# A change to a kernel

A Trainium2 kernel in Tile. Each change is traced through the code before it is run; then its result is given, and at the end why.

## The inputs

From the reference program:

~~~python
D_MODEL = 1024
BATCH = 1
SEQ = 1024
DEPTH = 2
HEAD_DIM = 64
POOL_WIDTH = D_MODEL // 4
POOL_WINDOWS = (2, 4, 8, 16)
N_POOL_GROUPS = len(POOL_WINDOWS)
POOL_GC = POOL_WIDTH // N_POOL_GROUPS
ATTN_WIDTH = D_MODEL - POOL_WIDTH
N_ATTN_HEADS = ATTN_WIDTH // HEAD_DIM
DIL_PATTERNS = ((128, 1), (512, 4), (2048, 16))
HEADS_PER_PATTERN = N_ATTN_HEADS // len(DIL_PATTERNS)
ROT_DIM = HEAD_DIM // 4
ROPE_THETA = 500000.0
BLK = 128
D_FF = 4 * D_MODEL
PLE_DIM = 256
EPS = 1e-6
kernel_name = "hybrid_pool_dilated_attn_block"
_drawn_inputs = setup_inputs
def setup_inputs(seed: int = 0) -> dict:
    key = jax.random.key(seed)
    ks = jax.random.split(key, 16)
    f32 = jnp.float32
    n_in = POOL_WIDTH + 3 * ATTN_WIDTH
    return {
        "x": jax.random.normal(ks[0], (BATCH, SEQ, D_MODEL), f32),
        "p": jax.random.normal(ks[1], (DEPTH, BATCH, SEQ, PLE_DIM), f32),
        "positions": jnp.broadcast_to(jnp.arange(SEQ, dtype=jnp.int32), (BATCH, SEQ)),
        "norm1": 1.0 + 0.02 * jax.random.normal(ks[2], (DEPTH, D_MODEL), f32),
        "w_in": jax.random.normal(ks[3], (DEPTH, D_MODEL, n_in), f32) * D_MODEL ** -0.5,
        "pool_w": jax.random.normal(ks[4], (DEPTH, N_POOL_GROUPS, POOL_GC, POOL_GC), f32) * POOL_GC ** -0.5,
        "pool_scale": 1.0 + 0.02 * jax.random.normal(ks[5], (DEPTH, POOL_WIDTH), f32),
        "w_out": jax.random.normal(ks[6], (DEPTH, POOL_WIDTH + ATTN_WIDTH, D_MODEL), f32) * (POOL_WIDTH + ATTN_WIDTH) ** -0.5,
        "norm2": 1.0 + 0.02 * jax.random.normal(ks[7], (DEPTH, D_MODEL), f32),
        "w_up": jax.random.normal(ks[8], (DEPTH, D_MODEL, D_FF), f32) * D_MODEL ** -0.5,
        "w_down": jax.random.normal(ks[9], (DEPTH, D_FF, D_MODEL), f32) * D_FF ** -0.5,
        "norm3": 1.0 + 0.02 * jax.random.normal(ks[10], (DEPTH, D_MODEL), f32),
        "w_gate": jax.random.normal(ks[11], (DEPTH, D_MODEL, D_MODEL), f32) * D_MODEL ** -0.5,
        "w_ple": jax.random.normal(ks[12], (DEPTH, PLE_DIM, D_MODEL), f32) * PLE_DIM ** -0.5,
        "final_norm": 1.0 + 0.02 * jax.random.normal(ks[13], (D_MODEL,), f32),
    }
def setup_inputs(seed=0):
    import zlib
    import numpy as np
    out = dict(_drawn_inputs(seed))
    spreads = {}
    factors = {'norm1': 5.388,
     'pool_scale': 5.692,
     'norm3': 200.0,
     'final_norm': 20.915,
     'norm2': 8.0,
     'p': 4.846,
     'w_gate': 6.936,
     'w_ple': 4.843}
    for name, (base, spread) in spreads.items():
        noise = np.random.default_rng([zlib.crc32(name.encode()), seed]).standard_normal(out[name].shape)
        drawn = base * np.exp(spread * noise) if base else spread * noise
        out[name] = __import__('jax').numpy.asarray(drawn.astype(out[name].dtype))
    for name, factor in factors.items():
        out[name] = (out[name] * factor).astype(out[name].dtype)
    return out
~~~

## The kernel

This version passes the check below. Parts that the changes do not touch are left out, as marked.

~~~python
import heapq
import math
import numpy as np
import concourse.bass as bass
import concourse.tile as tile
from concourse import mybir
F32 = mybir.dt.float32
F32R = mybir.dt.float32r
I32 = mybir.dt.int32
AF = mybir.ActivationFunctionType
OP = mybir.AluOpType
S = 1024
D = 1024
NK = D // 128
DEPTH = 2
# ... lines 16 to 21 left out
C_ID = 0
C_MASK = (128, 384, 640)
C_INVF, C_SGN, C_ROT, C_NROT, C_INVW, C_CNT = 768, 769, 770, 771, 772, 774
C_ALL = 774 + 32
G_N1, G_N2, G_N3, G_FIN, G_PS, G_ALL = 0, 16, 32, 48, 56, 60
# ... lines 27 to 52 left out
class Clock:
    def __init__(self):
        self.now = 0.0
        self.heap = []
        self.n = 0
        self.waiting = set()
    def at(self, delay, fn):
        self.n += 1
        heapq.heappush(self.heap, (self.now + delay, self.n, fn))
    def tick(self, ns):
# ... lines 63 to 74 stand in the diff
    def until(self, done):
        while not done():
            heapq.heappop(self.heap)[2]()
def body(nc, tc, pools, A, out):
    sb, small, ps, dr = pools
    ck = Clock()
    def blk(name, dt=F32, shape=(128, 1024)):
        return sb.tile(list(shape), dt, name=name, tag="b")
    def bank(name, tag, shape=(128, 512)):
        return ps.tile(list(shape), F32, name=name, tag=tag)
    def f(t):
        return t.bitcast(F32)
    def hs(hf):
        return slice(hf * 512, hf * 512 + 512)
    cst = small.tile([128, C_ALL], F32, name="cst", bufs=1)
    ident = cst[:, C_ID:C_ID + 128]
    xt = [blk(f"x{t}") for t in range(8)]
    xr = A["x"].rearrange("b (j r) d -> r (b j) d", r=8)
# ... lines 93 to 99 stand in the diff
    for nm, off, n in (("norm1", G_N1, 16), ("norm2", G_N2, 16), ("norm3", G_N3, 16),
                       ("pool_scale", G_PS, 4)):
        nc.scalar.dma_start(out=grow[off:off + n], in_=A[nm].rearrange("l (k p) -> (l k) p", p=128))
    nc.scalar.dma_start(out=grow[G_FIN:G_FIN + 8],
                        in_=A["final_norm"].rearrange("(k p) -> k p", p=128))
# ... lines 105 to 111 stand in the diff
                i = self.loaded
                self.raw[i] = []
                for src, k0, nk, c0, ncol, gain in self.groups[i]:
                    t = blk(f"{self.name}r{i}", F32, (128, nk, ncol))
                    nc.sync.dma_start(out=t, in_=src[k0 * 128:(k0 + nk) * 128, c0:c0 + ncol]
# ... lines 117 to 139 stand in the diff
            self.begun = i + 1
# ... lines 141 to 162 stand in the diff
        wi, wo, wu, wd, wg = (A[n][L] for n in ("w_in", "w_out", "w_up", "w_down", "w_gate"))
        g1 = G_N1 + 8 * L
# ... lines 165 to 186 left out
    WP = Weights(pgroups, "wp")
# ... lines 188 to 193 left out
    gt = small.tile([128, G_ALL], F32, name="gt", bufs=1)
# ... lines 195 to 198 left out
    def cc(c):
        return cst[:, c:c + 1]
# ... lines 201 to 207 stand in the diff
        for hf in range(2):
            p = bank("posb", "s")
            nc.tensor.matmul(p, row, posf[:, hs(hf)], start=True, stop=True)
            nc.vector.tensor_scalar(ang[:, hs(hf)], p, cc(C_INVF), None, op0=OP.mult)
# ... lines 212 to 224 left out
        nc.scalar.activation(sn, ang, AF.Sin, scale=cc(C_SGN))
# ... lines 226 to 232 left out
    class Norm:
# ... lines 234 to 239 left out
        def add(self, src, hf):
            if self.sq is None:
                self.sq = blk(f"sq_{self.name}")
            if self.first[hf]:
                self.first[hf] = False
                nc.scalar.activation(self.sq[:, hs(hf)], src, AF.Square)
# ... lines 246 to 251 stand in the diff
            if p is None:
                p = bank(f"ss_{self.name}", "o")
# ... lines 254 to 265 stand in the diff
            nc.vector.tensor_scalar(q, q, -0.5, 1.5, op0=OP.mult, op1=OP.add)
            nc.vector.tensor_tensor(r, r, q, op=OP.mult)
            self.rt = r
        def bcast(self):
            self.bc = blk(f"rs_{self.name}")
            for hf in range(2):
                p = bank(f"rb_{self.name}{hf}", "e")
                for i in range(4):
# ... lines 274 to 279 stand in the diff
            for fn in self.pend:
                fn()
            self.pend = []
        def later(self, fn):
            if self.ready:
                fn()
            else:
                self.pend.append(fn)
# ... lines 288 to 309 stand in the diff
        return blk(name + "H", F32R), blk(name + "L", F32R)
    def products(p, w, rhs, cols, first=True, last=True):
        n = len(w)
        for i in range(n):
            (wh, wl), (h, l) = w[i], rhs[i]
            ck.need((id(h), cols.start // 512))
            nc.tensor.matmul(p, wh, h[:, cols], start=first and i == 0, stop=False)
            nc.tensor.matmul(p, wh, l[:, cols], start=False, stop=False)
            nc.tensor.matmul(p, wl, h[:, cols], start=False, stop=last and i == n - 1)
            ck.tick(650.0)
    def wk(w, ks, c0=0):
        h, l = w[0]
        return [(h[:, k, c0:c0 + 128], l[:, k, c0:c0 + 128]) for k in ks]
    norm = Norm("a0")
    hT = [pair(f"h0_{m}") for m in range(8)]
    rot = rotary()
    next(rot)
    ssq = small.tile([128, 8], F32, name="ssq", bufs=1)
    def x_sq(t):
        j = blk("xsq")
        nc.scalar.activation(j, xt[t], AF.Square, accum_out=ssq[:, t:t + 1])
    def x_turn(hf, m, tag):
        p = bank(f"xp{hf}{m}", tag)
# ... lines 333 to 347 stand in the diff
    ck.at(9500.0, lambda: tabs.extend(next(rot)))
    ck.at(9000.0, lambda: nc.scalar.dma_start(out=cst[:, 128:C_INVF], in_=A["consts"][:, 128:C_INVF]))
    def layer(L, hT, norm, tabs):
        last = L == DEPTH - 1
        st_d = dr.tile([2, S, 8], F32, name=f"st_d{L}")
        ml = [small.tile([128, 8, 8], F32, name=f"ml{g}_{L}", tag=f"ml{g}", bufs=1)
              for g in range(3)]
        mlp = [small.tile([128, 8, 8], F32, name=f"mlp{g}_{L}", tag=f"mlp{g}", bufs=1)
# ... lines 356 to 366 left out
        def scaled_tables():
            c, s = blk(f"c{L}"), blk(f"s{L}")
            nc.vector.tensor_tensor(c, tabs[0], norm.bc, op=OP.mult)
# ... lines 370 to 378 stand in the diff
            if g == 1:
                return t.rearrange("p (l b s a) -> p s l b a", l=4, b=2, s=2)[:, hf]
            return t[:, hs(hf)]
        def from_half(a, g):
            if g == 0:
                return a.rearrange("p (r n a) -> p r n a", r=4, n=8)
            if g == 1:
                return a.rearrange("p (l b a) -> p l b a", l=4, b=2)
            return a
        def rot_evac(p, dst, g, hf):
            t = blk("rot")
            a, b = t[:, :512], t[:, 512:]
# ... lines 391 to 400 stand in the diff
                norm.room()
                p = bank(f"in{L}", "mm")
                products(p, wk(w, range(8)), hT, hs(hf))
# ... lines 404 to 410 stand in the diff
                    for m in range(2):
                        if len(ws) <= m:
                            ws.append(W.next())
                        norm.room()
# ... lines 415 to 421 left out
        oT = {}
        vdone = set()
        def vok(g, n, p):
            return ((2, n) if g == 2 else (g, p, n // 4)) in vdone
        def in_v(g):
            vs = []
            for m in range(2):
                vt = blk(f"vt{g}{m}_{L}")
                v = blk(f"v{g}{m}_{L}", F32, (128, 8, 128))
                def evac(p, hf, vt=vt):
                    nc.vector.tensor_tensor(to_group(vt, g, hf), from_half(p, g),
                                            from_half(norm.bc[:, hs(hf)], g), op=OP.mult)
                in_tile(evac)
                vs.append(v)
                def turn(b, vt=vt, v=v, m=m):
                    p = bank(f"vp{g}_{L}", "e", (128, 4, 128))
# ... lines 438 to 554 stand in the diff
            r = slice(rows, 128)
            if d < 8:
                eng.tensor_tensor(dst[r, d * 128:], src[r, d * 128:], src[r, :1024 - d * 128], op=OP.add)
            w = dst[r, :d * 128].rearrange("p (r j) -> p r j", r=d)
# ... lines 559 to 562 left out
        sums = {}
# ... lines 564 to 576 left out
        def mix_out(m):
            u = us[m]
            y = blk(f"py{m}")
            for i in range(2):
                r = slice(64 * i, 64 * i + 64)
                s = sums[m][i]
                nc.vector.scalar_tensor_tensor(y[r], s[r], cst[r, C_INVW + m:C_INVW + m + 1], u[r],
                                               op0=OP.mult, op1=OP.subtract)
                def head(t):
                    return t[r].rearrange("p (r j) -> p r j", r=8)[:, :, 0:2]
                ct = cst[r, C_CNT + 16 * m:C_CNT + 16 * m + 16].rearrange("p (r j) -> p r j", r=8)
# ... lines 588 to 610 stand in the diff
            nc.vector.tensor_tensor(mx, mlp[0][:, :, 0:4], mlp[1][:, :, 0:4], op=OP.max)
# ... lines 612 to 618 stand in the diff
            nc.vector.tensor_tensor(dn, dn, lf[:, 2], op=OP.add)
# ... lines 620 to 644 stand in the diff
            for kk in range(8):
                h, l = hT[kk]
                wh, wl = (x[:, kk % 4] for x in w[kk // 4])
                nc.tensor.matmul(p, h[:, tc_], wh, start=kk == 0, stop=False)
                nc.tensor.matmul(p, l[:, tc_], wh, start=False, stop=False)
                nc.tensor.matmul(p, h[:, tc_], wl, start=False, stop=kk == 7)
# ... lines 651 to 699 stand in the diff
            ys = []
            for m in range(8):
                w = W.next()
                y = pair(f"y{m}")
                ys.append(y)
                for hf in range(2):
                    norm2.room()
                    p = bank(f"up{L}", "mm")
                    products(p, wk(w, range(8)), hg, hs(hf))
                    def evac(p=p, hf=hf, y=y):
# ... lines 710 to 722 stand in the diff
                    hg3.append(pair(f"g3_{m}_{L}"))
                for hf in range(2):
                    p = bank(f"dn{L}", "mm")
                    products(p, wk(w, range(8)), ys, hs(hf))
                    a = acc[m][:, hs(hf)]
                    nc.vector.tensor_tensor(a, a, p, op=OP.add)
# ... lines 729 to 761 stand in the diff
            for m in range(8):
                w = W.next()
# ... lines 764 to 773 left out
        nxt = Norm("fin")
        orow = out.rearrange("b (j r) d -> r (b j) d", r=8)
        def finish_tile(t, i):
            ot = blk("ot")
            for m in range(8):
                ck.need((id(acc[m]), t // 4))
            for q in range(2):
                p = bank("fp", "e")
# ... lines 782 to 787 stand in the diff
                    nc.scalar.activation(ot[:, hs(q)], p, AF.Copy, scale=nxt.rt[:, i:i + 1])
            nc.sync.dma_start(out=orow[t], in_=ot)
        for hf in range(2):
            for m in range(8):
                w = W.next()
                if m % 4 == 0:
                    wp = WP.next(prefetch=False)
                    if hf * 8 + m < 12:
                        WP.load_to(WP.i + 1)
                if m % 4 == 3:
# ... lines 798 to 810 stand in the diff
        src = A["p"][L].rearrange("b (j r) d -> (b j) r d", r=8)
        for a in range(2):
            nc.sync.dma_start(out=pr[a], in_=src[:, 4 * a:4 * a + 4])
        pT = [pair(f"p{m}_{L}") for m in range(2)]
        def turn():
            for hf in range(2):
                for m in range(2):
                    p = bank("pp", "e")
# ... lines 819 to 835 stand in the diff
    nc = bacc.Bacc("TRN2", target_bir_lowering=False, num_devices=1)
# ... lines 837 to 846 left out
    with tile.TileContext(nc) as tc:
        with tc.tile_pool(name="sb", bufs=NB) as sb, tc.tile_pool(name="small", bufs=6) as small, \
                tc.tile_pool(name="dr", bufs=1, space=bass.MemoryType.DRAM) as dr, \
                tc.tile_pool(name="ps", bufs=2, space=bass.MemoryType.PSUM) as ps, \
                tc.manual_schedule():
            class PS:
                def tile(self, shape, dt, name, tag):
                    return ps.tile(shape, dt, name=name, tag=tag, bufs={"mm": 3, "s": 2, "e": 2, "o": 1}[tag])
# ... lines 855 to 857 left out
~~~

## The check

Each version is built for the chip and then run in the instruction-level simulator with its race detector on. The run must end, and the outputs must be finite and agree with the reference within bounds. A version can fail by a data race, a semaphore race, a deadlock, NaN or inf, wrong values, a read of memory that it has not written, or a refusal by the build. The simulator fills memory that was never written with NaN and refuses most reads of bytes that still belong to an earlier tile. Tile gives a tile its slot at its first write; tiles of one tag take their slots in the order in which the code first writes them, while other ready work may be reordered; a deadlock over slots is found when the kernel is built.

## Change 1, to the kernel above

~~~diff
--- before.py
+++ after.py
@@ -63,12 +63,19 @@
         self.now += ns
         while self.heap and self.heap[0][0] <= self.now:
             heapq.heappop(self.heap)[2]()
-    def hold(self, delay, key, fn):
-        self.waiting.add(key)
-        def run():
-            fn()
-            self.waiting.discard(key)
-        self.at(delay, run)
+    def go(self, gen, key=None, delay=0.0):
+        if key is not None:
+            self.waiting.add(key)
+        def step():
+            d = next(gen, None)
+            if d is not None:
+                self.at(d, step)
+            elif key is not None:
+                self.waiting.discard(key)
+        if delay:
+            self.at(delay, step)
+        else:
+            step()
     def need(self, key):
         while key in self.waiting:
             heapq.heappop(self.heap)[2]()
@@ -93,7 +100,7 @@
     nc.sync.dma_start(out=cst[:, :128], in_=A["consts"][:, :128])
     for t in range(4):
         nc.sync.dma_start(out=xt[t], in_=xr[t])
-    pos_i = small.tile([1, S], I32, name="pos_i", bufs=1)
+    pos_i = blk("pos_i", I32)[0:1]
     nc.scalar.dma_start(out=pos_i, in_=A["positions"])
     nc.scalar.dma_start(out=cst[:, C_INVF:], in_=A["consts"][:, C_INVF:])
     grow = small.tile([G_ALL, 128], F32, name="grow", bufs=1)
@@ -105,7 +112,7 @@
     class Weights:
         def __init__(self, groups, name):
             self.groups, self.name = groups, name
-            self.raw, self.hl, self.todo = {}, {}, {}
+            self.raw, self.hl = {}, {}
             self.loaded = self.begun = self.i = 0
         def load_to(self, n):
             while self.loaded < min(n, len(self.groups)):
@@ -117,23 +124,27 @@
                                       .rearrange("(k p) c -> p k c", p=128))
                     self.raw[i].append(t)
                 self.loaded += 1
-        def ops(self, i):
+        def ops(self, i, gap):
             for j, (src, k0, nk, c0, ncol, gain) in enumerate(self.groups[i]):
                 raw = self.raw[i][j]
                 h, l = self.hl[i][j]
                 if gain is None:
                     nc.scalar.activation(h, raw, AF.Copy)
-                    yield
+                    yield 1300.0
                     nc.vector.tensor_tensor(l, raw, f(h), op=OP.subtract)
-                    yield
+                    yield gap
                     continue
+                def low(k):
+                    nc.vector.scalar_tensor_tensor(l[:, k], raw[:, k], gs[k], f(h[:, k]),
+                                                   op0=OP.mult, op1=OP.subtract)
+                gs = [gt[:, gain + k0 + k:gain + k0 + k + 1] for k in range(nk)]
                 for k in range(nk):
-                    g = gt[:, gain + k0 + k:gain + k0 + k + 1]
-                    nc.scalar.activation(h[:, k], raw[:, k], AF.Copy, scale=g)
-                    nc.vector.scalar_tensor_tensor(l[:, k], raw[:, k], g, f(h[:, k]),
-                                                   op0=OP.mult, op1=OP.subtract)
-                    yield
-        def begin(self, i, gap=900.0):
+                    nc.scalar.activation(h[:, k], raw[:, k], AF.Copy, scale=gs[k])
+                    if k:
+                        low(k - 1)
+                    yield gap
+                low(nk - 1)
+        def begin(self, i, gap=900.0, delay=0.0):
             if i >= len(self.groups) or i < self.begun:
                 return
             self.load_to(i + 1)
@@ -141,22 +152,17 @@
             self.hl[i] = [(blk(f"{self.name}h{i}", F32R, (128, nk, ncol)),
                            blk(f"{self.name}l{i}", F32R, (128, nk, ncol)))
                           for _, _, nk, _, ncol, _ in self.groups[i]]
-            it = self.todo[i] = self.ops(i)
-            def step():
-                if next(it, it) is not it:
-                    ck.at(gap, step)
-            step()
+            ck.go(self.ops(i, gap), (self.name, i), delay)
         def next(self, prefetch=True):
             i = self.i
             self.i += 1
             self.begin(i)
-            for _ in self.todo.pop(i):
-                pass
+            ck.need((self.name, i))
             self.raw.pop(i, None)
             self.hl.pop(i - 1, None)
             if prefetch:
                 self.load_to(i + 3)
-                self.begin(i + 1)
+                self.begin(i + 1, delay=600.0)
             return self.hl[i]
     groups, pgroups = [], []
     for L in range(DEPTH):
@@ -201,7 +207,7 @@
     def rotary():
         row = small.tile([1, 128], F32, name="row", bufs=1)
         nc.vector.memset(row, 1.0)
-        posf = small.tile([1, S], F32, name="posf", bufs=1)
+        posf = blk("posf")[0:1]
         nc.vector.tensor_copy(posf.rearrange("p (r j) -> p r j", r=8),
                               pos_i.rearrange("p (j r) -> p r j", r=8))
         ang = blk("ang")
@@ -246,6 +252,7 @@
                 return
             t = blk(f"sqt_{self.name}")
             nc.scalar.activation(t[:, :512], src, AF.Square)
+            yield 700.0
             nc.gpsimd.tensor_tensor(self.sq[:, hs(hf)], self.sq[:, hs(hf)], t[:, :512], op=OP.add)
         def compact(self, ts, p=None):
             n = len(ts)
@@ -254,12 +261,16 @@
                 for i, t in enumerate(ts):
                     nc.tensor.matmul(p[:, i:i + 1], self.sq[:, t * 128:t * 128 + 128], one,
                                      start=True, stop=True)
+                ck.now += 100.0 * n
+                yield 500.0
             v = small.tile([128, 8], F32, name=f"v_{self.name}", tag="nv", bufs=2)[:, :n]
             s = small.tile([128, 8], F32, name=f"s_{self.name}", tag="ns", bufs=2)[:, :n]
             r = small.tile([128, 8], F32, name=f"r_{self.name}", tag="nr", bufs=2)[:, :n]
             q = small.tile([128, 8], F32, name=f"q_{self.name}", tag="nq", bufs=2)[:, :n]
             nc.vector.tensor_scalar(v, p[:, :n], 1.0 / D, EPS, op0=OP.mult, op1=OP.add)
+            yield 300.0
             nc.scalar.activation(s, v, AF.Sqrt)
+            yield 1700.0
             nc.vector.reciprocal(r, s)
             nc.vector.tensor_tensor(q, r, r, op=OP.mult)
             nc.vector.tensor_tensor(q, q, v, op=OP.mult)
@@ -274,6 +285,8 @@
                     t = 4 * hf + i
                     nc.tensor.transpose(p[:, i * 128:i * 128 + 128],
                                         self.rt[:, t:t + 1].to_broadcast([128, 128]), ident)
+                ck.now += 430.0
+                yield 500.0
                 nc.scalar.activation(self.bc[:, hs(hf)], p, AF.Copy)
         def done(self):
             self.ready = True
@@ -288,22 +301,27 @@
         def room(self):
             if len(self.pend) >= 3:
                 ck.until(lambda: self.ready)
-        def start(self, d1, d2, after=None, sums=None):
-            ck.at(d1, lambda: self.compact(range(8), sums))
-            def fin():
-                self.bcast()
+        def start(self, delay, after=None, sums=None):
+            def chain():
+                yield from self.compact(range(8), sums)
+                yield 900.0
+                yield from self.bcast()
+                yield 700.0
                 if after:
                     after()
+                    yield 2500.0
                 self.done()
-            ck.at(d1 + d2, fin)
+            ck.go(chain(), delay=delay)
     def split(dst, src, hf, gain=None):
         h, l = dst
         s = hs(hf)
         if gain is None:
             nc.scalar.activation(h[:, s], src, AF.Copy)
+            yield 700.0
             nc.vector.tensor_tensor(l[:, s], src, f(h[:, s]), op=OP.subtract)
         else:
             nc.scalar.activation(h[:, s], src, AF.Copy, scale=gain)
+            yield 700.0
             nc.vector.scalar_tensor_tensor(l[:, s], src, gain, f(h[:, s]),
                                            op0=OP.mult, op1=OP.subtract)
     def pair(name):
@@ -333,15 +351,18 @@
         for i in range(4):
             nc.tensor.transpose(p[:, i * 128:i * 128 + 128],
                                 xt[4 * hf + i][:, m * 128:m * 128 + 128], ident)
-        split(hT[m], p, hf)
+        ck.now += 430.0
+        yield 500.0
+        yield from split(hT[m], p, hf)
     for t in range(4):
         x_sq(t)
     for m in range(8):
-        x_turn(0, m, ("mm", "s", "e")[m % 3])
+        for _ in x_turn(0, m, ("mm", "s", "e")[m % 3]):
+            pass
         if m == 3:
             W.begin(0, 300.0)
     for m in range(8):
-        ck.hold(800.0 + 900.0 * m, (id(hT[m][0]), 1), lambda m=m: x_turn(1, m, ("s", "e")[m % 2]))
+        ck.go(x_turn(1, m, ("s", "e")[m % 2]), (id(hT[m][0]), 1), 800.0 + 900.0 * m)
     for t in range(4, 8):
         ck.at(2000.0 + 1800.0 * (t - 4), lambda t=t: x_sq(t))
     tabs = []
@@ -370,9 +391,9 @@
             nc.vector.tensor_tensor(s, tabs[1], norm.bc, op=OP.mult)
             tb["c"], tb["s"] = c, s
         if L == 0:
-            norm.start(11000.0, 1500.0, scaled_tables, ssq)
+            norm.start(11000.0, scaled_tables, ssq)
         else:
-            norm.start(6500.0, 3500.0, scaled_tables)
+            norm.start(6000.0, scaled_tables)
         def to_group(t, g, hf):
             if g == 0:
                 return t.rearrange("p (n r a) -> p r n a", n=8, r=8)[:, 4 * hf:4 * hf + 4]
@@ -391,10 +412,10 @@
             nc.vector.stream_shuffle(a, p, SWAP)
             nc.vector.tensor_tensor(b, p, tb["c"][:, hs(hf)], op=OP.mult)
             nc.gpsimd.tensor_tensor(a, a, tb["s"][:, hs(hf)], op=OP.mult)
-            def add():
-                nc.vector.tensor_tensor(to_group(dst, g, hf), from_half(a, g), from_half(b, g),
-                                        op=OP.add)
-            ck.hold(2200.0, (id(dst), hf), add)
+            yield 2600.0
+            nc.vector.tensor_tensor(to_group(dst, g, hf), from_half(a, g), from_half(b, g), op=OP.add)
+        def go_rot(p, dst, g, hf):
+            ck.go(rot_evac(p, dst, g, hf), (id(dst), hf))
         def in_tile(evac):
             w = W.next()
             for hf in range(2):
@@ -404,7 +425,7 @@
                 norm.later(lambda p=p, hf=hf: evac(p, hf))
         def in_qk(name, g):
             ts = [blk(f"{name}{m}_{L}") for m in range(2)]
-            evs = [lambda p, hf, t=t: rot_evac(p, t, g, hf) for t in ts]
+            evs = [lambda p, hf, t=t: go_rot(p, t, g, hf) for t in ts]
             if L == 0 and name == "q0":
                 ws = [W.next()]
                 for hf in range(2):
@@ -438,117 +459,112 @@
                     for i in range(4):
                         n = 4 * b + i
                         nc.tensor.transpose(p[:, i], vt[:, n * 128:n * 128 + 128], ident)
+                    ck.now += 430.0
+                    yield 500.0
                     nc.scalar.activation(v[:, 4 * b:4 * b + 4], p, AF.Copy)
                     vdone.add((g, m, b))
-                ck.at(2500.0, lambda turn=turn: turn(0))
-                ck.at(3500.0, lambda turn=turn: turn(1))
+                ck.go(turn(0), delay=2000.0)
+                ck.go(turn(1), delay=3000.0)
             return vs
-        def unit(g, n, p, q, k, vget, o):
-            u = {}
+        stats = [0, 0, 0]
+        left = [8, 8, 8]
+        def stats_out(g, n):
+            if g == 2:
+                return
+            if g == 0:
+                dst = st_d[0].rearrange("(r n a) e -> n r a e", r=8, n=8)[n]
+            else:
+                dst = st_d[1].rearrange("(s x a) e -> x s a e", s=2, x=8)[n]
+            nc.gpsimd.dma_start(out=dst, in_=ml[g][:, n])
+            if n == 7:
+                nc.gpsimd.dma_start(out=mlp[g], in_=st_d[g].rearrange("(t c) e -> c t e", c=128))
+        def unit(g, n, ps_, q, k, vget, o, lag):
             two = (n > 0) if g == 0 else (n % 2 == 1) if g == 1 else False
             nb = 2 if two else 1
+            np_ = len(ps_)
             K = 128 * nb
-            mk = cst[:, C_MASK[g]:C_MASK[g] + 256] if g < 2 else cst[:, C_MASK[2]:C_MASK[2] + 128]
-            mk = mk[:, -K:] if g < 2 and nb == 2 else (mk[:, 128:256] if g < 2 else mk)
-            def a():
+            if g == 2:
+                mk = cst[:, C_MASK[2]:C_MASK[2] + 128]
+            else:
+                mk = cst[:, C_MASK[g] + 256 - K:C_MASK[g] + 256]
+            heads = [(i, hh, 2 * p + hh) for i, p in enumerate(ps_) for hh in range(2)]
+            for p in ps_:
                 for t in (q[p], k[p]):
                     for hf in range(2):
                         ck.need((id(t), hf))
-                sp = [bank(f"s{g}", "s", (128, 256)) for _ in range(2)]
-                k0 = (n - nb + 1) * 128
-                for hh in range(2):
-                    r = slice(64 * hh, 64 * hh + 64)
-                    nc.tensor.matmul(sp[hh][:, :K], q[p][r, n * 128:n * 128 + 128],
-                                     k[p][r, k0:k0 + K], start=True, stop=True)
-                sm = blk(f"sm{g}", F32, (128, 2, 256))
-                u["sm"] = sm
-                for hh in range(2):
-                    h = 2 * p + hh
-                    nc.vector.tensor_tensor_reduce(sm[:, hh, :K], sp[hh][:, :K], mk, 1.0, -3.0e38,
-                                                   OP.add, OP.max, ml[g][:, n, h:h + 1])
-                nm = small.tile([128, 2], F32, name="nm", tag="nm", bufs=6)
-                nc.vector.tensor_scalar(nm, ml[g][:, n, 2 * p:2 * p + 2], -0.125, None, op0=OP.mult)
-                for hh in range(2):
-                    h = 2 * p + hh
-                    nc.scalar.activation(sm[:, hh, :K], sm[:, hh, :K], AF.Exp, bias=nm[:, hh:hh + 1],
-                                         scale=0.125, accum_out=ml[g][:, n, 4 + h:5 + h])
-                ck.now += 218.0 * nb
-                stats[g] += 1
-                if g < 2 and p == 1:
-                    if g == 0:
-                        dst = st_d[0].rearrange("(r n a) e -> n r a e", r=8, n=8)[n]
-                    else:
-                        dst = st_d[1].rearrange("(s x a) e -> x s a e", s=2, x=8)[n]
-                    nc.gpsimd.dma_start(out=dst, in_=ml[g][:, n])
-                    if n == 7:
-                        nc.gpsimd.dma_start(out=mlp[g], in_=st_d[g].rearrange("(t c) e -> c t e", c=128))
-            def b():
-                ep = bank(f"e{g}", "e", (128, 4, 128))
-                for hh in range(2):
-                    for kb in range(nb):
-                        nc.tensor.transpose(ep[:, hh * nb + kb],
-                                            u["sm"][:, hh, kb * 128:kb * 128 + 128], ident)
-                if g == 2:
-                    if n % 4 == 0:
-                        ets[p] = blk("et2", F32, (128, 8, 128))
-                    et = ets[p][:, 2 * (n % 4):2 * (n % 4) + 2]
-                else:
-                    et = blk(f"et{g}", F32, (128, 4, 128))
-                u["et"] = et
-                if (2 * n + p) % 2:
-                    nc.vector.tensor_copy(et[:, :2 * nb], ep[:, :2 * nb])
-                else:
-                    nc.scalar.activation(et[:, :2 * nb], ep[:, :2 * nb], AF.Copy)
-                ck.now += 107.0 * 2 * nb
-            def c():
-                if not vok(g, n, p):
-                    ck.at(1000.0, c)
-                    return
-                op = bank(f"o{g}", "o", (128, 128))
-                for hh in range(2):
-                    for kb in range(nb):
-                        nc.tensor.matmul(op[64 * hh:64 * hh + 64], vget(n - nb + 1 + kb, 2 * p + hh),
-                                         u["et"][:, hh * nb + kb], start=kb == 0, stop=kb == nb - 1)
+            sp = [bank(f"s{g}", "s", (128, np_, K)) for _ in range(2)]
+            k0 = (n - nb + 1) * 128
+            for i, hh, h in heads:
+                r = slice(64 * hh, 64 * hh + 64)
+                p = ps_[i]
+                nc.tensor.matmul(sp[hh][:, i], q[p][r, n * 128:n * 128 + 128],
+                                 k[p][r, k0:k0 + K], start=True, stop=True)
+            ck.now += 218.0 * nb * np_
+            yield 350.0
+            sm = blk(f"sm{g}", F32, (128, np_, 2, K))
+            for i, hh, h in heads:
+                nc.vector.tensor_tensor_reduce(sm[:, i, hh], sp[hh][:, i], mk, 1.0, -3.0e38,
+                                               OP.add, OP.max, ml[g][:, n, h:h + 1])
+            nm = small.tile([128, 2 * np_], F32, name="nm", tag="nm", bufs=6)
+            h0 = 2 * ps_[0]
+            nc.vector.tensor_scalar(nm, ml[g][:, n, h0:h0 + 2 * np_], -0.125, None, op0=OP.mult)
+            yield 500.0 + 300.0 * nb * np_
+            for j, (i, hh, h) in enumerate(heads):
+                nc.scalar.activation(sm[:, i, hh], sm[:, i, hh], AF.Exp, bias=nm[:, j:j + 1],
+                                     scale=0.125, accum_out=ml[g][:, n, 4 + h:5 + h])
+            stats[g] += np_
+            yield 900.0 * np_ + 300.0
+            if ps_[-1] == 1:
+                stats_out(g, n)
+            ep = bank(f"e{g}", "e", (128, np_, 2, nb, 128))
+            for i, hh, h in heads:
+                for kb in range(nb):
+                    nc.tensor.transpose(ep[:, i, hh, kb], sm[:, i, hh, kb * 128:kb * 128 + 128], ident)
+            ck.now += 107.0 * 2 * nb * np_
+            yield 300.0
+            et = blk(f"et{g}", F32, (128, np_, 2, nb, 128))
+            if (n + ps_[0]) % 2:
+                nc.vector.tensor_copy(et, ep)
+            else:
+                nc.scalar.activation(et, ep, AF.Copy)
+            yield 900.0 + lag
+            while not all(vok(g, n, p) for p in ps_):
+                yield 500.0
+            op = bank(f"o{g}", "o", (128, np_, 128))
+            for i, hh, h in heads:
+                for kb in range(nb):
+                    nc.tensor.matmul(op[64 * hh:64 * hh + 64, i], vget(n - nb + 1 + kb, h),
+                                     et[:, i, hh, kb], start=kb == 0, stop=kb == nb - 1)
+            ck.now += 107.0 * 2 * nb * np_
+            yield 300.0
+            for i, p in enumerate(ps_):
                 if g == 0:
                     nc.scalar.activation(o[p].rearrange("p (r n a) -> p n r a", r=8, n=8)[:, n],
-                                         op.rearrange("p (r a) -> p r a", r=8), AF.Copy)
+                                         op[:, i].rearrange("p (r a) -> p r a", r=8), AF.Copy)
                 elif g == 1:
                     nc.scalar.activation(o[p].rearrange("p (s x a) -> p x s a", s=2, x=8)[:, n],
-                                         op.rearrange("p (s a) -> p s a", s=2), AF.Copy)
+                                         op[:, i].rearrange("p (s a) -> p s a", s=2), AF.Copy)
                 else:
-                    nc.scalar.activation(o[p][:, n * 128:n * 128 + 128], op, AF.Copy)
-                ck.now += 218.0 * nb
-                left[g] -= 1
-            return a, b, c
-        left = [16, 16, 16]
-        stats = [0, 0, 0]
-        ets = {}
-        c2 = {}
-        def attend(g, q, k, vget, base, gap, d1, d2):
+                    nc.scalar.activation(o[p][:, n * 128:n * 128 + 128], op[:, i], AF.Copy)
+        def attend(g, q, k, vget, base, gap, lag=0.0):
             o = [blk(f"o{g}{p}_{L}") for p in range(2)]
             oT[g] = o
             i = 0
             for n in range(8):
-                for p in range(2):
-                    a, b, c = unit(g, n, p, q, k, vget, o)
-                    ck.at(base + gap * i, a)
-                    ck.at(base + gap * i + d1, b)
-                    if g < 2:
-                        ck.at(base + gap * i + d1 + d2, c)
-                    else:
-                        c2[n, p] = c
+                for ps_ in (((0, 1),) if g == 2 else ((0,), (1,))):
+                    ck.go(unit(g, n, ps_, q, k, vget, o, lag), ("o", g, n, ps_[-1]), base + gap * i)
                     i += 1
         for g in range(2):
             q = in_qk(f"q{g}", g)
             k = in_qk(f"k{g}", g)
             v = in_v(g)
             attend(g, q, k, lambda n, h, v=v: v[h // 2][:, n, 64 * (h % 2):64 * (h % 2) + 64],
-                   5000.0, 3400.0, 5000.0, 3000.0)
+                   5000.0, 3400.0)
         q = in_qk("q2", 2)
         k = in_qk("k2", 2)
         v2 = [blk(f"v2{a}_{L}", F32, (128, 4, 256)) for a in range(2)]
         attend(2, q, k, lambda n, h: v2[n // 4][:, n % 4, 64 * h:64 * h + 64],
-               3000.0, 1350.0, 4000.0, 0.0)
+               3500.0, 2500.0)
         us = [blk(f"u{m}_{L}") for m in range(2)]
         cat = {}
         def shift(eng, dst, src, d, rows):
@@ -588,23 +604,33 @@
                 t = small.tile([128, 8, 2], F32, name="pt", tag="pt", bufs=2)
                 nc.vector.tensor_tensor(t[r], head(s), ct, op=OP.mult)
                 nc.vector.tensor_tensor(head(y), t[r], head(u), op=OP.subtract)
-            cat[m] = pair(f"cat{m}_{L}")
+                yield 1600.0
+            c = G_PS + 2 * L + m
             for hf in range(2):
                 p = bank(f"pm{m}", "e")
                 nc.tensor.matmul(p, pw[:, m], y[:, hs(hf)], start=True, stop=True)
-                c = G_PS + 2 * L + m
-                split(cat[m], p, hf, gt[:, c:c + 1])
-            ck.now += 1716.0
+                ck.now += 858.0
+                yield 400.0
+                yield from split(cat[m], p, hf, gt[:, c:c + 1])
         for m in range(2):
             def u_evac(p, hf, m=m):
                 nc.vector.tensor_tensor(us[m][:, hs(hf)], p, norm.bc[:, hs(hf)], op=OP.mult)
             in_tile(u_evac)
             mix_sums(m)
-        ck.at(4000.0, lambda: mix_out(0))
-        ck.at(15000.0, lambda: mix_out(1))
+            cat[m] = pair(f"cat{m}_{L}")
+            for hf in range(2):
+                ck.waiting.add((id(cat[m][0]), hf))
+        def mixed(m):
+            yield from mix_out(m)
+            for hf in range(2):
+                ck.waiting.discard((id(cat[m][0]), hf))
+        ck.go(mixed(0), delay=3000.0)
+        ck.go(mixed(1), delay=13000.0)
         jd = small.tile([128, 3, 8, 4], F32, name="jd", tag="jd", bufs=1)
         def joint():
-            ck.until(lambda: stats == [16, 16, 16])
+            while stats != [16, 16, 16]:
+                yield 500.0
+            yield 1500.0
             mx = small.tile([128, 8, 4], F32, name="jm", tag="jm", bufs=1)
             lf = small.tile([128, 3, 8, 4], F32, name="jl", tag="jl", bufs=1)
             dn = small.tile([128, 8, 4], F32, name="jn", tag="jn", bufs=1)
@@ -612,7 +638,9 @@
             nc.vector.tensor_tensor(mx, mx, mlp[2][:, :, 0:4], op=OP.max)
             for g in range(3):
                 nc.vector.tensor_tensor(jd[:, g], mlp[g][:, :, 0:4], mx, op=OP.subtract)
+            yield 900.0
             nc.scalar.activation(jd, jd, AF.Exp, scale=0.125)
+            yield 400.0
             for g in range(3):
                 nc.vector.tensor_tensor(lf[:, g], mlp[g][:, :, 4:8], jd[:, g], op=OP.mult)
             nc.vector.tensor_tensor(dn, lf[:, 0], lf[:, 1], op=OP.add)
@@ -620,25 +648,35 @@
             nc.vector.reciprocal(dn, dn)
             for g in range(3):
                 nc.vector.tensor_tensor(jd[:, g], jd[:, g], dn, op=OP.mult)
-        def weigh(g, p):
+        def weigh(g, p, hf):
+            ck.need("joint")
             i = 2 * g + p
-            cat[2 + i] = pair(f"cat{2 + i}_{L}")
-            we = blk("we", F32, (128, 8, 128))
+            if g == 2:
+                for n in range(4 * hf, 4 * hf + 4):
+                    ck.need(("o", 2, n, 1))
+            we = blk("we", F32, (128, 8, 128))[:, :4]
             nc.scalar.activation(we.rearrange("p t (h d) -> p t h d", h=2),
-                                 jd[:, g, :, 2 * p:2 * p + 2][:, :, :, None]
-                                 .to_broadcast([128, 8, 2, 64]), AF.Copy)
-            for hf in range(2):
-                pp = bank(f"wb{L}", "s")
-                for j in range(4):
-                    nc.tensor.transpose(pp[:, j * 128:j * 128 + 128], we[:, 4 * hf + j], ident)
-                o = oT[g][p][:, hs(hf)]
-                nc.vector.tensor_tensor(o, o, pp, op=OP.mult)
-                split(cat[2 + i], o, hf)
-            ck.now += 8 * 107.0
+                                 jd[:, g, 4 * hf:4 * hf + 4, 2 * p:2 * p + 2][:, :, :, None]
+                                 .to_broadcast([128, 4, 2, 64]), AF.Copy)
+            yield 1000.0
+            pp = bank(f"wb{L}", "s")
+            for j in range(4):
+                nc.tensor.transpose(pp[:, j * 128:j * 128 + 128], we[:, j], ident)
+            ck.now += 428.0
+            yield 300.0
+            o = oT[g][p][:, hs(hf)]
+            nc.vector.tensor_tensor(o, o, pp, op=OP.mult)
+            yield 800.0
+            yield from split(cat[2 + i], o, hf)
         w = W.next()
-        ck.hold(2000.0, "joint", joint)
-        for i in range(4):
-            ck.hold(5000.0 + 3600.0 * i, ("cat", 2 + i), lambda i=i: weigh(i // 2, i % 2))
+        ck.go(joint(), "joint", 500.0)
+        n = 0
+        for hf in range(2):
+            for i in range(4):
+                if hf == 0:
+                    cat[2 + i] = pair(f"cat{2 + i}_{L}")
+                ck.go(weigh(i // 2, i % 2, hf), (id(cat[2 + i][0]), hf), 5500.0 + 1800.0 * n)
+                n += 1
         for t in range(8):
             p = bank(f"v2p{L}", "mm", (128, 256))
             tc_ = slice(t * 128, t * 128 + 128)
@@ -651,49 +689,37 @@
                 if kk < 7:
                     ck.tick(330.0)
             nc.scalar.activation(v2[t // 4][:, t % 4], p, AF.Copy, scale=norm.rt[:, t:t + 1])
-            vdone.add((2, t))
+            ck.at(600.0, lambda t=t: vdone.add((2, t)))
             ck.tick(330.0)
-            for pp_ in range(2):
-                ck.at(900.0 + 300.0 * pp_, c2[t, pp_])
-        ck.until(lambda: 0 in cat and 1 in cat)
-        for i in range(4):
-            ck.need(("cat", 2 + i))
+            if t in (4, 7):
+                for i in (4, 5):
+                    if t == 4:
+                        cat[2 + i] = pair(f"cat{2 + i}_{L}")
+                    hf = t // 7
+                    ck.go(weigh(2, i % 2, hf), (id(cat[2 + i][0]), hf), 2500.0 + 900.0 * (i - 4))
         acc, hg = [], []
         norm2 = Norm(f"b{L}")
         def out_evac(p, m, hf):
             h, l = hT[m]
             a = acc[m][:, hs(hf)]
             nc.vector.tensor_tensor(a, p, f(h[:, hs(hf)]), op=OP.add)
+            yield 200.0
             nc.gpsimd.tensor_tensor(a, a, f(l[:, hs(hf)]), op=OP.add)
-            def rest():
-                c = G_N2 + 8 * L + m
-                split(hg[m], a, hf, gt[:, c:c + 1])
-                norm2.add(a, hf)
-            ck.hold(2600.0, (id(hg[m][0]), hf), rest)
+            yield 1700.0
+            c = G_N2 + 8 * L + m
+            yield from split(hg[m], a, hf, gt[:, c:c + 1])
+            yield from norm2.add(a, hf)
+        catl = [cat[i] for i in range(8)]
         for m in range(8):
             w = W.next()
             acc.append(blk(f"acc{m}_{L}"))
             hg.append(pair(f"g2_{m}_{L}"))
-            if m == 0:
-                ps_ = [bank(f"po{L}", "mm") for _ in range(2)]
-                for hf in range(2):
-                    products(ps_[hf], wk(w, range(6)), [cat[i] for i in range(6)], hs(hf), last=False)
-                ck.until(lambda: left == [0, 0, 0])
-                weigh(2, 0)
-                weigh(2, 1)
-                for hf in range(2):
-                    products(ps_[hf], wk(w, range(6, 8)), [cat[i] for i in range(6, 8)], hs(hf),
-                             first=False)
-                    out_evac(ps_[hf], m, hf)
-                catl = [cat[i] for i in range(8)]
-                cat.clear()
-                continue
             for hf in range(2):
                 p = bank(f"po{L}", "mm")
                 products(p, wk(w, range(8)), catl, hs(hf))
-                out_evac(p, m, hf)
+                ck.go(out_evac(p, m, hf), (id(hg[m][0]), hf))
         catl = None
-        norm2.start(6500.0, 3500.0)
+        norm2.start(6000.0)
         norm3 = None
         hg3 = []
         for c in range(4):
@@ -710,13 +736,14 @@
                         r = blk("relu")[:, :512]
                         nc.vector.scalar_tensor_tensor(r, p, 0.0, norm2.bc[:, hs(hf)],
                                                        op0=OP.max, op1=OP.mult)
+                        yield 800.0
                         nc.scalar.activation(r, r, AF.Square)
-                        split(y, r, hf)
-                    norm2.later(evac)
+                        yield from split(y, r, hf)
+                    ck.waiting.add((id(y[0]), hf))
+                    norm2.later(lambda e=evac, y=y, hf=hf: ck.go(e(), (id(y[0]), hf)))
             if c == 3:
                 hg = None
                 norm3 = Norm(f"c{L}")
-                pT = ple_in(L)
             for m in range(8):
                 w = W.next()
                 if c == 3:
@@ -729,33 +756,38 @@
                     if c == 3:
                         def rest(a=a, m=m, hf=hf):
                             cg = G_N3 + 8 * L + m
-                            split(hg3[m], a, hf, gt[:, cg:cg + 1])
-                            norm3.add(a, hf)
-                        ck.hold(800.0, (id(hg3[m][0]), hf), rest)
+                            yield from split(hg3[m], a, hf, gt[:, cg:cg + 1])
+                            yield from norm3.add(a, hf)
+                        ck.go(rest(), (id(hg3[m][0]), hf), 800.0)
         ys = None
-        norm3.start(6500.0, 3500.0)
+        norm3.start(6000.0)
+        pT = ple_in(L)
         def gate_half(w, wp, m, hf, dst, nrm):
             norm3.room()
             p = bank(f"gt{L}", "mm")
             products(p, wk(w, range(8)), hg3, hs(hf))
             def evac():
+                ck.need("ple")
                 pq = bank(f"pl{L}", "s")
                 products(pq, wk(wp, range(2), (m % 4) * 128), pT, hs(hf))
                 t = blk("sig")[:, :512]
                 a = acc[m][:, hs(hf)]
                 nc.vector.tensor_tensor(t, p, norm3.bc[:, hs(hf)], op=OP.mult)
+                yield 800.0
                 nc.scalar.activation(t, t, AF.Sigmoid)
-                def rest():
-                    nc.vector.tensor_tensor(t, t, pq, op=OP.mult)
-                    nc.vector.tensor_tensor(a, a, t, op=OP.add)
-                    if dst is not None:
-                        split(dst, a, hf)
-                    nrm.add(a, hf)
-                    if dst is None:
-                        c = G_FIN + m
-                        nc.scalar.activation(a, a, AF.Copy, scale=gt[:, c:c + 1])
-                ck.hold(1500.0, (id(dst[0]) if dst else id(acc[m]), hf), rest)
-            norm3.later(evac)
+                yield 800.0
+                nc.vector.tensor_tensor(t, t, pq, op=OP.mult)
+                nc.vector.tensor_tensor(a, a, t, op=OP.add)
+                yield 1400.0
+                if dst is not None:
+                    yield from split(dst, a, hf)
+                yield from nrm.add(a, hf)
+                if dst is None:
+                    c = G_FIN + m
+                    nc.scalar.activation(a, a, AF.Copy, scale=gt[:, c:c + 1])
+            key = (id(dst[0]) if dst else id(acc[m]), hf)
+            ck.waiting.add(key)
+            norm3.later(lambda: ck.go(evac(), key))
         if not last:
             nxt = Norm(f"a{L + 1}")
             hn = []
@@ -782,6 +814,8 @@
                 for mm in range(4):
                     nc.tensor.transpose(p[:, mm * 128:mm * 128 + 128],
                                         acc[4 * q + mm][:, t * 128:t * 128 + 128], ident)
+                ck.now += 430.0
+                yield 400.0
                 if q:
                     nc.vector.tensor_scalar(ot[:, hs(q)], p, nxt.rt[:, i:i + 1], None, op0=OP.mult)
                 else:
@@ -798,13 +832,15 @@
                     WP.begin(WP.i)
                 gate_half(w, wp, m, hf, None, nxt)
             if hf == 0:
-                ck.at(6000.0, lambda: nxt.compact(range(4)))
+                ck.go(nxt.compact(range(4)), delay=8000.0)
                 for i in range(4):
-                    ck.at(11000.0 + 3000.0 * i, lambda i=i: finish_tile(i, i))
+                    ck.go(finish_tile(i, i), delay=13000.0 + 3000.0 * i)
         ck.until(lambda: not ck.heap)
-        nxt.compact(range(4, 8))
+        ck.go(nxt.compact(range(4, 8)))
+        ck.until(lambda: not ck.heap)
         for i in range(4):
-            finish_tile(4 + i, i)
+            for _ in finish_tile(4 + i, i):
+                pass
         return None, None
     def ple_in(L):
         pr = [blk(f"pr{a}", F32, (128, 4, 256)) for a in range(2)]
@@ -819,17 +855,19 @@
                     for i in range(4):
                         nc.tensor.transpose(p[:, i * 128:i * 128 + 128],
                                             pr[hf][:, i, m * 128:m * 128 + 128], ident)
-                    split(pT[m], p, hf)
-        ck.at(20000.0, turn)
+                    ck.now += 430.0
+                    yield 400.0
+                    yield from split(pT[m], p, hf)
+        ck.go(turn(), "ple", 5000.0)
         WP.load_to(WP.i + 1)
-        ck.at(60000.0, lambda: WP.begin(WP.i))
+        ck.at(5000.0, lambda: WP.begin(WP.i))
         return pT
     for L in range(DEPTH):
         hT, norm = layer(L, hT, norm, tabs if L == 0 else None)
         tabs = None
 _INS = ["x", "p", "positions", "norm1", "w_in", "pool_w", "pool_scale", "w_out", "norm2", "w_up",
         "w_down", "norm3", "w_gate", "w_ple", "final_norm"]
-NB = 47
+NB = 49
 def kernel(**inputs):
     import concourse.bacc as bacc
     from concourse.bass_utils import run_bass_kernel_spmd
~~~

### Trace

1. Hunks in order. `Clock.hold` becomes `go`, which drives generators. `pos_i` and `posf` move from `small` to tag "b". `Weights.ops` yields delays, with `low` one k behind, and `next` uses `ck.need`. `Norm.add`, `compact`, `bcast`, `split` and `x_turn` become generators. `norm.start` takes one delay. `rot_evac`, `turn` and `unit` become generators; `unit` takes both p for g 2 (tags "s", "e", "o", "b"; `nm` has 2*np_ columns). `mix_out`, `joint` and `weigh` (now per half) yield. The v2 loop launches `weigh(2, ...)`. `out_evac`, the up `evac`, `rest`, the gate `evac`, `finish_tile` and the `ple_in` turn are generators. NB goes from 47 to 49.

2. Space. `small` loses two [1,1024] 4-byte tiles with bufs=1, 4096 bytes per partition each, 8192 in all. "b" gains two slots of 1024*4 = 4096, also 8192. `nm` grows from 8 to 16 bytes at bufs=6, at most 48 bytes before padding. The net change is practically nil.

3. First writers of the moved tiles. `pos_i` is `blk("pos_i", I32)[0:1]`, written whole by the positions DMA and read by the `tensor_copy` into `posf`, which the K=1 matmul reads. Only partition 0 is touched in both. Closed.

4. PSUM shapes. g 2: sp (128,2,128) is 1 KiB; ep (128,2,2,1,128) is 512 fp32, one bank; op (128,2,128) is 1 KiB. g 0 and 1 with nb=2: sp (128,1,256), ep (128,1,2,2,128) = 512 fp32. All fit a 2 KiB bank.

5. Does `start=True` for i=1 damage i=0 in the same bank? The Trainium skill's PSUM page says that the first flag clears bits, not data. In sp every matmul is a complete group. In op for g 2, nb=1, so each is complete. For g<2, np_=1 and the two hh outputs lie in different quadrants, with kb=0 and kb=1 consecutive per hh. Nothing half-summed loses its bit.

6. Copy of `ep` to `et`: every element of ep is transposed into (i, hh, kb all covered) and both tiles are contiguous with equal shapes. VectorE and ScalarE may read PSUM. The four free dims after the partition have a size-1 member in each case and merge. Masks: `C_MASK[g] + 256 - K` gives the last K columns, 128:256 for nb=1. g 2 has K=128 and its own mask. Legal and equal.

7. `ops`: at trip k=0 ScalarE writes h[:,0]; at k=1 it writes h[:,1] and then `low(0)` runs; after k=nk-1 and the yield, `low(nk-1)` runs. All l columns are written before the generator ends and discards (name, i). `next` needs that key. `begin` returns early for i < begun, and the key is either still waiting or finished. Closed.

8. Are consumers ever emitted before producers? hT: key set by `go` at once. hg: `go(out_evac)` sets the key. ys: `ck.waiting.add` comes before `norm2.later`. The gate destination: likewise. pT: `ck.need("ple")`. cat0 and cat1: keys added when `pair` is made, discarded by `mixed`. cat2..5: keys set by `go(weigh)` for both halves. cat6 and cat7: hf 0 at t=4, hf 1 at t=7. `catl` is formed after all eight exist. `products` needs (id(h), half) before each matmul. Closed.

9. `compact` has no key. norm2: the last `out_evac` takes 200+1700+700+700 = 3300 before the sq add, against a start of 6000. norm3: 800+700+700 = 2200 against 6000. Next layer or final: the yields sum to 800+800+1400+700+700 = 4400 at most, against 6000 and 8000, but each one is popped only at the next 650 tick, so the sum alone does not show the add first: at 8000 it still comes first, at 6000 it does not. The second final compact follows an empty heap. Closed for norm2, norm3 and the final norm, not for the next layer's.

10. mlp: stats are counted at the Exp step and `stats_out` runs 1200 later for np_=1. `joint` polls, then yields 1500 before reading mlp, so the DMAs into mlp are emitted first. For n=7, p=1 is the last unit and p=0 started 3400 earlier. Closed.

11. `need` pops without moving `now`; a poller re-pushes at now+500. Can a poller starve an event and spin for ever? `joint` begins after q2, k2 (4 tiles, 41600) and u (20800), so 62400 after attend 1, whose last unit starts at 5000+3400*15 = 56000 and counts by 57450. The g 2 last unit starts at 21000, and 20800 of u plus 8*1292 of added clock precedes `joint`. `weigh` needs "joint" 5000 later, while joint takes 500+1500+900+400. The g 2 pollers wait on vdone, set 600 after each evacuation by main ticks; `weigh(2, ·, 0)` needs n 0..3 2500 after t=4, and hf 1 2500 after t=7. W weights have 600+8*900 = 7800 of delays, but on the 650 ticks they would finish at about 650+8*1300 = 11050, past the 10400 of a tile, and `ck.need` in `next` pops the rest. No spin found.

12. PSUM slots under interleaving. Tag "o" has one slot: op is read 300 after its write. A second op within 300 would hold TensorE until that ScalarE read, and the v2 evacuation on ScalarE follows kk=7 without a tick. Can two ops fall in there? vdone(2,t) are about 2640 apart, so the g 2 ops come one at a time. Tag "s" in the gate: `done` flushes two evacs; the third pq waits for the first's read. Products tick 1300 each and the third half still has ticks of its own to run, so the first's `t*pq` is emitted before the third pq, and no VectorE work before it depends on the third. Closed.

13. "b" slots around t=4..5 of v2: hT 16, v2 2, o 6, waiting et 4, cat0..5 up to 12 (cat1 later, with us1 and its sums in its place), we 1, weights about 4+2+1. This gives 48 to 50 against 49. A full pool only delays a first write while earlier work can free slots: the et tiles go as units run, and o0 and o1 after each hf 1 weigh. Whether ScalarE, blocked at a first write, also holds a v2 evacuation that a release needs cannot be settled, since the deciding lines (mix_sums, pw, groups) are left out. It stays a possible deadlock.

14. Values: rows of `we` are `jd[:, g, 4hf:4hf+4]`, transposed per j, matching the old `we[:, 4hf+j]`. `split` order within a half is unchanged. No arithmetic differs in these.

15. Weighing: no fault is certain. The riskiest accesses are the g 2 `et` tiles held until v2, closed by `vok` and the one-at-a-time ops, with NB up by two. A slot deadlock is the main residual; the forecast is a pass.

Verdict before the run: it passes the check (chance of passing: 66 in 100).

### Result

The version passed the check.

## Why change 1 passed

A near version deadlocked:

~~~text
DeadlockException: Deadlock detected!
Tile wl36_4387 (needed by I-4401, InstTensorTensor from kernel.py::134) is waiting for a slot of tag 'b' of pool 'sb' (bufs=47); all of that tag's slots are held by acc0_0_3206, acc1_0_3299, acc2_0_3370, acc3_0_3443, acc4_0_3516, acc5_0_3589, acc6_0_3662, acc7_0_3735, g2_0_0H_3207, g2_0_0L_3208, g2_1_0H_3300, g2_1_0L_3301, g2_2_0H_3371, g2_2_0L_3372, g2_3_0H_3444, g2_3_0L_3445, g2_4_0H_3517, g2_4_0L_3518, g2_5_0H_3590, g2_5_0L_3591, g2_6_0H_3663, g2_6_0L_3664, g2_7_0H_3736, g2_7_0L_3737, relu_4382, rs_b0_3898, wh35_4318, wh36_4386, wl35_4319, wr36_4316, wr37_4384, y0H_3808, y0L_3809, y1H_3892, [cut]
[cut]
~~~

From that version to this one:

~~~diff
--- before.py
+++ after.py
@@ -101,5 +101,5 @@
     for t in range(4):
         nc.sync.dma_start(out=xt[t], in_=xr[t])
-    pos_i = small.tile([1, S], I32, name="pos_i", bufs=1)
+    pos_i = blk("pos_i", I32)[0:1]
     nc.scalar.dma_start(out=pos_i, in_=A["positions"])
     nc.scalar.dma_start(out=cst[:, C_INVF:], in_=A["consts"][:, C_INVF:])
@@ -208,5 +208,5 @@
         row = small.tile([1, 128], F32, name="row", bufs=1)
         nc.vector.memset(row, 1.0)
-        posf = small.tile([1, S], F32, name="posf", bufs=1)
+        posf = blk("posf")[0:1]
         nc.vector.tensor_copy(posf.rearrange("p (r j) -> p r j", r=8),
                               pos_i.rearrange("p (j r) -> p r j", r=8))
@@ -745,5 +745,4 @@
                 hg = None
                 norm3 = Norm(f"c{L}")
-                pT = ple_in(L)
             for m in range(8):
                 w = W.next()
@@ -763,4 +762,5 @@
         ys = None
         norm3.start(6000.0)
+        pT = ple_in(L)
         def gate_half(w, wp, m, hf, dst, nrm):
             norm3.room()
@@ -859,7 +859,7 @@
                     yield 400.0
                     yield from split(pT[m], p, hf)
-        ck.go(turn(), "ple", 20000.0)
+        ck.go(turn(), "ple", 5000.0)
         WP.load_to(WP.i + 1)
-        ck.at(60000.0, lambda: WP.begin(WP.i))
+        ck.at(5000.0, lambda: WP.begin(WP.i))
         return pT
     for L in range(DEPTH):
@@ -868,5 +868,5 @@
 _INS = ["x", "p", "positions", "norm1", "w_in", "pool_w", "pool_scale", "w_out", "norm2", "w_up",
         "w_down", "norm3", "w_gate", "w_ple", "final_norm"]
-NB = 47
+NB = 49
 def kernel(**inputs):
     import concourse.bacc as bacc
~~~

The easiest place to break is the pool of tag "b" at the hand-over from up to down. The near version's message lists 31 holders before the y tiles: eight `acc`, sixteen `g2`, `relu`, `rs_b0`, `wh35`, `wh36`, `wl35`, `wr36`, `wr37`. The list is in name order, so the cut part is most likely the remaining y tiles. With sixteen y tiles (eight `pair`s) that is exactly 47, and `wl36` is the 48th. `acc`, `g2` and y all have readers still to come, so none can go.

The up `evac` is now split by `yield 800.0` and the yields in `split`, so `relu` lives on while `begin(i + 1, delay=600.0)` opens the next weights. Likely the read that frees `relu`, or something it waits on, stands behind the `wl36` write; the message names no such pair.

`NB = 49` gives `wl36` a slot and leaves one more. `blk("pos_i", I32)[0:1]` and `blk("posf")[0:1]` pay for it: 8192 bytes leave `small` and 8192 enter "b". The kernel before the change passed with 47; probably because its up `evac` issued the square and `split` together, though no run isolates that. The rule, a blocked first write when every slot is held, comes from the message. No run has `NB = 49` alone.

On a chip. No chip run of this version is shown, and a pass in the simulator leaves that open.

The trace in hindsight. The forecast was right. Step 2 decided most: it added up the exchange of 8192 bytes that pays for two slots. Step 13 chose the right resource, tag "b" against 49, but counted it at the v2 loop; the near version's full pool is at up and down, where the trace made no count. It also rested on left-out lines (`mix_sums`, `pw`, `groups`) and ended open. The result settles that doubt for this build: neither place deadlocks with 49. One number in step 11 is false: of the 1292 that each g 2 unit adds to the clock, the last 428 is added after the `vok` wait, and `vdone` for g 2 is filled only in the v2 loop, after `joint` is launched. At most 8*864 = 6912 therefore precedes `joint`; with the 20800 of u this still covers the last unit's count at about 22450, so the step's conclusion stands.

To carry over. When evacuations that ran in one go are spread over yields, recount the slots of the shared tag at each hand-over where long-lived tiles, the delayed temporary and the prefetched weights meet, and compare the sum with `bufs`.
